# A change to a kernel

A Trainium2 kernel in raw Bass. Each change is traced through the code before it is run; then its result is given, and at the end why.

## The inputs

From the reference program:

~~~python
D_MODEL = 1024
BATCH = 1
SEQ = 512
DEPTH = 1
CHUNK = 64
Q_BLOCK = 128
MEM_TOKENS = 256
D_MIX = D_MODEL
RWKV_HEAD = 64
RWKV_WIDTH = D_MIX // 2
RWKV_HEADS = RWKV_WIDTH // RWKV_HEAD
DECAY_LORA = 64
AAA_LORA = 64
GATE_LORA = 128
RWKV_COLS = 3 * RWKV_WIDTH + DECAY_LORA + AAA_LORA + GATE_LORA
GN_EPS = 64e-5
DIFF_WIDTH = D_MIX - RWKV_WIDTH
DIFF_HEADS = 4
DIFF_VDIM = DIFF_WIDTH // DIFF_HEADS
DIFF_QKDIM = DIFF_VDIM // 2
DIFF_COLS = 3 * DIFF_WIDTH
D_IN_TOTAL = RWKV_COLS + DIFF_COLS
MEM_HEADS = 4
MEM_HEAD_DIM = D_MODEL // MEM_HEADS
D_FF = 4 * D_MODEL
RMS_EPS = 1e-5
NEG_INF = -1e30
DEPTH_2 = 2
HEAD_DIM = 128
EPS = 1e-6
N_HEADS_A = 4
A_WIDTH = N_HEADS_A * HEAD_DIM
IDX_HEADS = 8
IDX_DIM = 64
IDX_TOPK_MAX = 256
N_HEADS_B = 4
GLA_DK = 64
GLA_DV = 128
GLA_GATE_RANK = 16
GLA_TAU = 16.0
B_WIDTH = N_HEADS_B * GLA_DV
N_HEADS_C = 8
C_WIDTH = N_HEADS_C * HEAD_DIM
SB_QBLOCK = 128
ROPE_THETA = 500000.0
ROPE_FRACTION = 4
D_FF_2 = 4 * D_MODEL
def setup_inputs(seed=0):
    out = dict(first_inputs(seed))
    for name, value in second_inputs(seed + 1).items():
        if name != "x":
            out[name + "_2"] = value
    return out
def setup_inputs(seed=0):
    import zlib
    import numpy as np
    out = dict(_drawn_inputs(seed))
    spreads = {}
    factors = {'a0': 2.705,
     'k_k': 2.719,
     'lnx_b': 4.222,
     'norm_mem_w': 6.081,
     'norm_src_w': 4.614,
     'gq_a_2': 8.0,
     'gk_a_2': 8.0,
     'g_gla_2': 6.909,
     'gq_c_2': 8.0,
     'gk_c_2': 8.0}
    for name, (base, spread) in spreads.items():
        noise = np.random.default_rng([zlib.crc32(name.encode()), seed]).standard_normal(out[name].shape)
        drawn = base * np.exp(spread * noise) if base else spread * noise
        out[name] = __import__('jax').numpy.asarray(drawn.astype(out[name].dtype))
    for name, factor in factors.items():
        out[name] = (out[name] * factor).astype(out[name].dtype)
    return out
~~~

## The kernel

This version passes the check below. Parts that the changes do not touch are left out, as marked.

~~~python
from contextlib import ExitStack
import math
import numpy as np
import concourse.bass as bass
from concourse import mybir
F32 = mybir.dt.float32
F32R = mybir.dt.float32r
ACT = mybir.ActivationFunctionType
ALU = mybir.AluOpType
AX = mybir.AxisListType
LN_EXP = "natural_log_exp_and_others"
P = 128
S = 512
KT = 8
TT = S // P
# ... lines 16 to 51 left out
VECS = [("norm_mix", 8), ("norm_mem", 8), ("norm_src", 8), ("norm_mlp", 8), ("norm_final", 8),
        ("g_mix0", 8), ("g_ffn0", 8), ("g_mix1", 8), ("g_ffn1", 8),
        ("mu", 14), ("w0", 4), ("a0", 4), ("k_k", 4), ("k_a", 4), ("r_k", 4), ("lnx_w", 4), ("lnx_b", 4),
        ("lam", 4), ("subln", 1), ("gq_a", 1), ("gk_a", 1), ("gq_c", 1), ("gk_c", 1), ("g_gla", 1),
# ... lines 56 to 121 left out
        self.sems, self.own, self.n, self.latest = sems, own, {}, None
    def inc(self, name=None):
        name = name or self.own
        self.n[name] = self.n.get(name, 0) + 1
        self.latest = (self.sems[name], self.n[name])
        return self.sems[name], 1
def build(nc, x_d, mem_d, w_d, c_d, v_d, out_d):
    ctx = ExitStack()
    with ctx:
# ... lines 131 to 139 left out
        HN, (HNR,) = sb_both("HN", [P, KT, S])
# ... lines 141 to 143 left out
        NA = 64
        AR, AR_PARTS = sb_both("AR", [P, NA, S])
        C = sb("C", [P, N_CONST])
        V = sb("V", [P, N_VEC])
        SM = sb("SM", [P, 192])
        PB = [ctx.enter_context(nc.psum_tensor(f"PB{i}", [P, S], F32)) for i in range(8)]
        names = ["w_used", "w_round", "w_split", "x_hi", "x_lo", "vt_ev", "vt_tr", "hid_sq", "hid_hi", "half_h", "act_step",
                 "dve_step", "stage", "mem_in", "c_in", "c_rest", "v_in", "stored", "norm_h", "norm_sq", "norm_acc", "norm_ms",
                 "norm_rs", "norm_out", "sq_used", "fin_sq", "fin_used", "fin_rs1", "fin_ms2", "fin_rs2", "rs_ab", "rs_tok", "rs_tok_ev",
                 "ev_act", "ev_dve", "c_ev", "lora_in", "kk_sq", "bonus_in", "prep_mm", "prep_act", "prep_dve", "sig_ready",
                 "kkln_in", "kk_rs", "cs_ready", "exp_ready", "exp_used", "lam_in", "lam_mm", "lam_exp", "sc_mm", "sc_max",
                 "sc_exp", "prob", "tr_mm", "tr_ev", "pv_mm", "o_ev", "on_sq", "on_mm", "on_rs", "on_out", "ch_in", "ch_tr",
                 "ch_trev", "tu_mm", "tu_in", "aq_mm", "aq_ev", "bq_mm", "bq_ev", "l_in", "lv_x", "lv_xev", "lv_tu", "lv_tev",
                 "lv_uev", "p1_mm", "p1_ev", "ta_mm", "ta_ev", "w1_mm", "w1_ev", "g_ev", "sa_mm", "ys_mm",
# ... lines 158 to 164 stand in the diff
        slot_loaded = [ctx.enter_context(nc.semaphore(f"slot_loaded{i}")) for i in range(RING)]
        def cst(name, a=0, b=None):
            o, n = CO[name]
            return C[:, o + a:o + (n if b is None else b)]
        def vec(name, a=0, b=None):
            o, n = VO[name]
            return V[:, o + a:o + (n if b is None else b)]
        def sc(name):
            return cst("scalars", SC[name], SC[name] + 1)
        flat = AR[:, :, :].rearrange("p a n -> p (a n)")
        PW = S + 1
        PX = flat[:, 0:14 * PW].rearrange("p (m n) -> p m n", n=PW)
        LORA, GD, K0, R0, V0 = 0, 1, 2, 6, 10
        SIG, CS, AG, KK, BON, GT = (AR[:, a:a + 4, :] for a in (15, 19, 23, 27, 31, 35))
# ... lines 179 to 185 left out
        STEPS = {"diff": [(h, t) for h in range(4) for t in range(TT)],
                 "mem": [(h, t) for h in range(4) for t in range(TT)],
                 "A": [(h, t) for h in range(4) for t in range(TT)],
                 "C": [(h, t) for h in range(8) for t in range(TT)]}
# ... lines 190 to 213 left out
        AQ_, BQ_, TU_, X_, L_ = ((41, 43), (45, 47), (49, 21), 51, (52, 53))
        TOKA, TOKB, TOKK, TOKV = ([pk(a, 1, 128) for a in ab] for ab in ((54, 63), (55, 56), (57, 58), (59, 60)))
# ... lines 216 to 229 left out
        SPLITS = {"mix": [53, 54, 55, 56, 57, 59, 60, 58], "src": None, "out": range(24, 32), "mem": range(24, 32),
                  "mo": range(0, 8), "mlp0": range(48, 56), "ab": [34, 56, 57, 58, 59, 60, 61, 62],
                  "oab": range(18, 26), "mlp1": range(40, 48), "c": range(48, 56), "oc": range(8, 16),
                  "mlp2": range(40, 48)}
        ORDER = {"oab": (4, 5, 6, 7, 0, 1, 2, 3)}
# ... lines 235 to 237 left out
        def x_full(x, k):
            return MN[:, k, :] if x == "src" else MO[:, k, :] if x == "mo" else CQ[:, k, :] if x == "oc" else HN[:, k, :]
# ... lines 240 to 244 left out
        IQ, IK, MISC = AR[:, 0:4, :], AR[:, 4, :], AR[:, 47, :]
        QA, KA, VA = AR[:, 6:10, :], AR[:, 10:14, :], AR[:, 14:18, :]
        GQ, GK, GV, OG = AR[:, 18:20, :], AR[:, 20:22, :], AR[:, 22:26, :], AR[:, 26:30, :]
# ... lines 248 to 250 left out
        FLN, RS1, FMS, RSAB = AR[:, 41, :], AR[:, 42, :], AR[:, 43, :], AR[:, 63, :]
# ... lines 252 to 254 left out
        GQE, GKE, ATT = AR[:, 48:50, :], AR[:, 50:52, :], AR[:, 52:56, :]
# ... lines 256 to 258 left out
        GSQ = AR[:, 44:48, :]
# ... lines 260 to 265 left out
        VT = {"diff": 0, "mem": 4, "ab": 12, "c": 20}
        EV2 = 50
        EV3 = EV2 + 13
        QK_AT, V_AT = range(10, 26, 2), range(11, 26, 2)
        EVD = {i: n + 1 for n, i in enumerate([*range(5, 10), *QK_AT, *range(26, 30)])}
# ... lines 271 to 273 left out
        INDEX_STEPS = [(t, h) for t in range(1, TT) for h in range(8)]
# ... lines 275 to 314 left out
        def _(act):
# ... lines 316 to 321 left out
            def f(out, in_, func, **k):
                return act.activation(out, in_, func, **k)
# ... lines 324 to 335 left out
            def round_plane(x, k):
                f(x_hi(x, k), x_full(x, k), ACT.Copy).then_inc(*A.inc("x_hi"))
# ... lines 338 to 363 left out
            for p in range(4):
                act.wait_ge(sems["prep_mm"], p + 1)
                f(SIG[:, p, :], PB[4 + p][:, :], ACT.Sigmoid, bias=vec("w0", p, p + 1)).then_inc(*A.inc("prep_act"))
            for p in range(4):
                act.wait_ge(sems["prep_mm"], 4 + p + 1)
                f(AG[:, p, :], PB[4 + p][:, :], ACT.Sigmoid, bias=vec("a0", p, p + 1)).then_inc(*A.inc("prep_act"))
# ... lines 370 to 405 left out
            for i in range(len(steps) + PIPE + 2):
# ... lines 407 to 418 left out
                if 0 <= j < len(steps) and steps[j][1] == TT - 1:
# ... lines 420 to 425 left out
                if 0 <= j < len(steps) and steps[j][1] == TT - 1:
# ... lines 427 to 443 left out
            def y_evict(t):
                act.wait_ge(sems["y_mm"], t + 1)
                for c in range(2):
                    o = t * P + 64 * c
                    f(HN[:, 0:4, o:o + 64], PB[5 + c][:, 0:256].rearrange("p (a n) -> p a n", n=64), ACT.Copy).then_inc(*A.inc("y_ev"))
            for n in range(4):
                tokens_ev(0, n, (7, 3, 7, 5)[n])
            for t in range(TT):
# ... lines 452 to 471 left out
            y_evict(TT - 1)
            act.dma_start(MT, mem_d).then_inc(sems["mem_in"], 16)
            act.preload_act_table_set("natural_log")
            for p in range(4):
                act.wait_ge(sems["gn_c"], p + 1)
                f(SIG[:, p, :], HN[:, p, :], ACT.Square).then_inc(*A.inc("gn_sq"))
# ... lines 478 to 515 left out
            for i in range(len(steps) + PIPE):
# ... lines 517 to 524 left out
                if i >= PIPE:
# ... lines 526 to 529 left out
                    if t == TT - 1:
                        act.wait_ge(sems["o_ev"], i - PIPE + 1)
                        round_plane("mo", 2 * h)
                        round_plane("mo", 2 * h + 1)
                if i % 2 and i < 12:
                    mem_query(2 + i // 2)
            split_residual(N_MLP, "mlp0", lambda k: vec("norm_mlp", k, k + 1), RL, ACC)
# ... lines 537 to 546 left out
            for k in range(KT):
                act.wait_ge(sems["norm_h"], RES[N_FINAL] + k + 1)
                f(x_hi("ab", k), H[:, k, :], ACT.Copy, scale=GFM[:, k:k + 1]).then_inc(*A.inc("x_hi"))
# ... lines 550 to 552 left out
                f(FSQ2[:, k % 2, :] if k else ACC2, H[:, k, :], ACT.Square, scale=vec("norm_final", k, k + 1))\
# ... lines 554 to 561 left out
            act.wait_ge(*A.latest)
            f(FLN, FLN, ACT.Exp, scale=-0.5).then_inc(*A.inc("fin_rs2"))
            def token_rs(n):
                act.wait_ge(sems["rs_tok"], n + 1)
                f(RSTOK, PB[4][:, 0:TT], ACT.Copy).then_inc(*A.inc("rs_tok_ev"))
                act.wait_ge(*A.latest)
            def scaled_tokens(dst, bank):
                for t in range(TT):
                    ins = f(dst[:, tile(t)], PB[bank][:, tile(t)], ACT.Copy, scale=RSTOK[:, t:t + 1])
                ins.then_inc(*A.inc("ev_act"))
            def head_rstd(j, bank, out, done, nm, nr):
                act.wait_ge(sems[nm], j + 1)
                if j >= 2:
                    act.wait_ge(sems[done], j - 1)
# ... lines 576 to 582 stand in the diff
                    n = V_AT.index(i - 1)
                    act.wait_ge(sems["vt_tr"], VT["ab"] + n + 1)
                    scaled_tokens(v_plane(n), 2)
                if i < 5 or i in V_AT:
                    dst = IQ[:, i, :] if i < 4 else IK if i == 4 else v_plane(V_AT.index(i))
                    act.wait_ge(sems["w_used"], UNIT["i_q"] + i + 1)
                    f(dst, PB[i % 2][:, :], ACT.Copy).then_inc(*A.inc("ev_act" if i < 5 else "vt_ev"))
                if i == 26:
                    for n in range(2):
                        act.wait_ge(sems["ke_tr"], n + 1)
# ... lines 593 to 600 stand in the diff
                        f(GE[1][:, p, :], GE[0][:, p, :], ACT.Abs).then_inc(*A.inc())
                    act.wait_ge(*A.latest)
                    f(GE[1], GE[1], ACT.Exp, scale=-1.0).then_inc(*A.inc())
                    act.wait_ge(*A.latest)
                    f(GE[1], GE[1], ACT.Ln, bias=sc("one")).then_inc(*A.inc("gate_ln"))
                if 8 <= i < 12:
                    for n in range(6 * (i - 8), 6 * (i - 8) + 6):
                        w = (INDEX_STEPS[n][0] + 1) * P
                        act.wait_ge(sems["idx_mm"], n + 1)
                        if n >= 2:
                            act.wait_ge(sems["idx_acc"], n - 1)
                        f(RLU[:, n % 2, 0:w], PB[6 + n % 2][:, 0:w], ACT.Relu, scale=0.125).then_inc(*A.inc("idx_r"))
                if i in QK_AT:
                    j = QK_AT.index(i)
                    if j >= 2:
                        act.wait_ge(sems["a_mm"], j - 1)
                    act.wait_ge(sems["ev_dve"], EVD[i])
# ... lines 618 to 625 left out
                    act.wait_ge(*A.latest)
                    f(GE[l % 2], GE[l % 2], ACT.Exp, scale=-1.0 / 16).then_inc(*A.inc("lv_e"))
                if i == 12:
                    act.wait_ge(sems["g_ed"], 1)
                    f(GEB, GB, ACT.Exp, scale=1.0 / 16).then_inc(*A.inc("g_eb"))
                    f(GED, GED, ACT.Exp, scale=1.0 / 16).then_inc(*A.inc("g_ede"))
                if i == 28:
                    for h in range(4):
                        act.wait_ge(sems["go_mm"], h + 1)
                        f(GSQ[:, h, :], PB[4 + h][:, :], ACT.Square).then_inc(*A.inc("go_sq"))
            act.preload_act_table_set(LN_EXP)
            for h in range(4):
                act.wait_ge(sems["go_nm"], h + 1)
                f(GSQ[:, h, :], PB[2 + h % 2][:, :], ACT.Ln, scale=1.0 / P, bias=sc("eps2")).then_inc(*A.inc("go_ln"))
# ... lines 640 to 648 stand in the diff
                if i < len(steps):
                    w = (steps[i][1] + 1) * P
                    act.wait_ge(sems["sc_max"], b + i + 1)
                    if i >= 2:
                        act.wait_ge(sems["tr_mm"], b + i - 1)
                    f(APR[:, i % 2, 0:w], PB[i % 2][:, 0:w], ACT.Exp, bias=nmax(i), accum_out=psum_of(i))\
# ... lines 655 to 660 stand in the diff
                    f(HN[:, h, tile(t)], PB[3 + (i - PIPE) % 2][:, 0:P], ACT.Copy).then_inc(*A.inc("o_ev"))
                    if t == TT - 1:
                        act.wait_ge(sems["o_ev"], 16 + i - PIPE + 1)
                        round_plane("oab", h)
            split_residual(N_FFN0, "mlp1", lambda k: vec("g_ffn0", k, k + 1), RL, ACC)
            rstd(N_FFN0, "eps2")
            mlp(1)
            split_residual(N_MIX1, "c", lambda k: vec("g_mix1", k, k + 1), RL, ACC)
            rstd(N_MIX1, "eps2")
            act.preload_act_table_set(LN_EXP)
            steps = STEPS["C"]
            b = BASE["C"]
            def c_transposed(j):
                w = (steps[j][1] + 1) * P
# ... lines 675 to 683 left out
            for r in C_ROUNDS:
# ... lines 685 to 730 left out
                if r >= 3:
# ... lines 732 to 734 left out
                    if t == 2:
                        act.wait_ge(sems["o_ev"], 32 + r - 2)
                        round_plane("oc", h)
            split_residual(N_FFN1, "mlp2", lambda k: vec("g_ffn1", k, k + 1), RL, ACC)
# ... lines 739 to 741 left out
        def _(dve):
# ... lines 743 to 748 left out
            def tt(out, a, b, op):
                return dve.tensor_tensor(out, a, b, op)
            def stt(out, a, scalar, b, op0, op1):
                return dve.scalar_tensor_tensor(out, a, scalar, b, op0, op1)
# ... lines 753 to 762 left out
            def rest(x, k, n=None):
                dve.wait_ge(sems["x_hi"], SPLIT_NO[x] * KT + (k if n is None else n) + 1)
                tt(x_lo(x, k), x_full(x, k), x_hi(x, k).bitcast(F32), ALU.subtract).then_inc(*D.inc("x_lo"))
            def scale_out(n, src, w, width=S, x=None):
                dve.wait_ge(sems["norm_rs"], RS_DONE[n])
                for k in range(KT):
                    stt(x_full(x, k) if x else src(k), src(k), vec(w, k, k + 1), RS[:, 0:width], ALU.mult, ALU.mult)\
                        .then_inc(*D.inc("norm_out"))
                if x:
                    for k in range(KT):
                        rest(x, k)
# ... lines 774 to 782 left out
            def split_residual(n, unit, bank, x, w, sq, acc, per=1):
                base = SPLIT_NO[x] * KT
                for k in range(KT + 1):
# ... lines 786 to 788 left out
                    if k:
                        dve.wait_ge(sems["x_hi"], base + k)
                        stt(x_lo(x, k - 1), H[:, k - 1, :], w(k - 1), x_hi(x, k - 1).bitcast(F32), ALU.mult, ALU.subtract)\
# ... lines 792 to 797 left out
            def hidden(n, half):
                done = 32 * n + 16 * half
                up = UNIT[f"up{n}{'ab'[half]}"]
                if half == 0:
                    dve.wait_ge(sems["norm_rs"], RS_DONE[RSN[n]])
                for j in range(17):
                    if j < 16:
# ... lines 805 to 807 left out
                        stt(RL[:, j % 2, :], PB[j % 4][:, :], 0.0, RS, ALU.max, ALU.mult).then_inc(*D.inc("relu"))
# ... lines 809 to 822 left out
            tt(LAMP, vec("lam", 0, 2), vec("lam", 2, 4), ALU.mult).then_inc(*D.inc("lam_in"))
            ts(SUBW, vec("subln"), 0.8, None, ALU.mult).then_inc(*D.inc())
            ts(KA1, vec("k_a"), -1.0, 1.0, ALU.mult, ALU.add).then_inc(*D.inc())
            tt(GFM, vec("norm_final"), vec("g_mix0"), ALU.mult).then_inc(*D.inc())
# ... lines 827 to 835 left out
            def shift(m, name=None):
# ... lines 837 to 840 left out
                stt(cur, TMP[:, m % 2, :], vec("mu", m, m + 1), cur, ALU.mult, ALU.add).then_inc(*D.inc(name))
# ... lines 842 to 846 left out
            for p in range(4):
                ts(KK[:, p, :], PX[:, K0 + p, 1:PW], vec("k_k", p, p + 1), None, ALU.mult).then_inc(*D.inc())
# ... lines 849 to 853 left out
            for p in range(4):
                dve.wait_ge(sems["prep_act"], 4 + p + 1)
                ts(TMP[:, p % 2, :], AG[:, p, :], vec("k_a", p, p + 1), KA1[:, p:p + 1], ALU.mult, ALU.add).then_inc(*D.inc())
# ... lines 857 to 859 left out
                stt(BON[:, p, :], PX[:, R0 + p, 1:PW], vec("r_k", p, p + 1), PX[:, K0 + p, 1:PW], ALU.mult, ALU.mult)\
# ... lines 861 to 886 left out
            for i in range(len(steps) + PIPE + 2):
                if i < len(steps):
                    w = (steps[i][1] + 1) * P
                    dve.wait_ge(sems["sc_mm"], i + 1)
                    banks = [PB[4 + 2 * (i % 2)], PB[5 + 2 * (i % 2)]]
                    for pb in banks:
                        tt(pb[:, w - 64:w], pb[:, w - 64:w], cst("chunk_bias"), ALU.add).then_inc(*D.inc())
                    dve.wait_ge(*D.latest)
                    for m, pb in enumerate(banks):
                        rd(nmax(i, m), pb[:, 0:w], ALU.max, negate=True).then_inc(*D.inc("sc_max" if m else None))
                j = i - 1
                if 0 <= j < len(steps):
# ... lines 899 to 906 left out
                    stt(PR1[:, j % 2, 0:w], PR1[:, j % 2, 0:w], recip(j, 0), PR2[:, j % 2, 0:w], ALU.mult, ALU.add)\
                        .then_inc(*D.inc("prob"))
                j = i - PIPE - 1
                if 0 <= j < len(steps) and steps[j][1] == TT - 1:
                    h = steps[j][0]
                    dve.wait_ge(sems["on_rs"], h + 1)
                    stt(HN[:, 4 + h, :], PB[2 + h % 2][:, :], SUBW, OLN, ALU.mult, ALU.mult).then_inc(*D.inc("on_out"))
# ... lines 914 to 924 left out
            def decays(t):
                ech = ECH[:, :, 2 * t:2 * t + 2].unsqueeze(3).to_broadcast([P, 4, 2, 64])
                for src, dst in ((AG[:, :, tile(t)], BP), (PX[:, K0:K0 + 4, 1 + t * P:1 + (t + 1) * P], KP)):
                    tt(dst.rearrange("p a (c n) -> p a c n", n=64), src.rearrange("p a (c n) -> p a c n", n=64), ech, ALU.mult)\
                        .then_inc(*D.inc("ch_in"))
            def masked(t, name, plane, banks, mask):
                dve.wait_ge(sems[name + "_mm"], t + 1)
                for q in range(2):
                    tt(quads(AR[:, plane + q, :], 2), quads(PB[banks[q]][:, :], 2), pair_mask(mask), ALU.mult)\
                        .then_inc(*D.inc(name + "_ev"))
            def first_inverse(t):
                dve.wait_ge(sems["tu_mm"], t + 1)
                dst = [AR[:, TU_[t % 2]:TU_[t % 2] + 2, 256 * q:256 * q + 256].rearrange("p k (e n) -> p k e n", n=64) for q in range(2)]
                for q in range(2):
                    tt(dst[q], quads(PB[5 + q][:, :], 2), pair_mask("m_low0"), ALU.mult).then_inc(*D.inc())
                dve.wait_ge(*D.latest)
                for q in range(2):
                    tt(dst[q], eye24, dst[q], ALU.subtract).then_inc(*D.inc("tu_in"))
# ... lines 943 to 972 left out
            for t in range(TT):
# ... lines 974 to 1001 left out
            for p in range(4):
                dve.wait_ge(sems["gn_mm"], p + 1)
                stt(HN[:, p, :], PB[p][:, :], -1.0 / 64, HN[:, p, :], ALU.mult, ALU.add).then_inc(*D.inc("gn_c"))
# ... lines 1005 to 1008 left out
            for p in range(4):
                dve.wait_ge(sems["gn_rs"], p + 1)
                stt(HN[:, p, :], HN[:, p, :], vec("lnx_w", p, p + 1), SIG[:, p, :], ALU.mult, ALU.mult).then_inc(*D.inc())
            dve.wait_ge(*D.latest)
            for p in range(4):
                stt(HN[:, p, :], HN[:, p, :], vec("lnx_b", p, p + 1), BON[:, p, :], ALU.add, ALU.add).then_inc(*D.inc())
            dve.wait_ge(*D.latest)
            for p in range(4):
                tt(HN[:, p, :], HN[:, p, :], GT[:, p, :], ALU.mult).then_inc(*D.inc("mix_out"))
            for k in range(KT):
                rest("out", k)
# ... lines 1020 to 1022 left out
            for i in range(len(steps) + 1):
# ... lines 1024 to 1033 left out
                if j >= 0 and steps[j][1] == TT - 1:
                    rest("mo", 2 * steps[j][0])
                    rest("mo", 2 * steps[j][0] + 1)
            rest("mo", 6)
            rest("mo", 7)
            split_residual(N_MLP, "mem_o", lambda k: k % 4, "mlp0", lambda k: vec("norm_mlp", k, k + 1), RL, ACC)
            mlp(0)
            base = SPLIT_NO["ab"] * KT
            for k in range(KT + 1):
# ... lines 1043 to 1045 left out
                if k:
                    dve.wait_ge(sems["x_hi"], base + k)
                    stt(x_lo("ab", k - 1), H[:, k - 1, :], GFM[:, k - 1:k], x_hi("ab", k - 1).bitcast(F32), ALU.mult, ALU.subtract)\
# ... lines 1049 to 1060 left out
            tt(RSAB, RS1, FLN, ALU.mult).then_inc(*D.inc("rs_ab"))
            dve.wait_ge(*D.latest)
            tt(COSI, cst("cos_i"), RSAB, ALU.mult).then_inc(*D.inc())
            tt(SINI, cst("sin_i"), RSAB, ALU.mult).then_inc(*D.inc())
            dve.wait_ge(*D.latest)
            ts(GQS, vec("gq_a"), P ** -0.5, None, ALU.mult).then_inc(*D.inc())
            ts(GCS, vec("gq_c"), P ** -0.5, None, ALU.mult).then_inc(*D.inc())
            def rope(j):
                cos, sin = (COSI, SINI) if j < 5 else (cst("cos_a"), cst("sin_a"))
                x = rope_plane(j)
                dve.wait_ge(sems["rope_mm"], j + 1)
                tt(T1, PB[3][:, :], sin, ALU.mult).then_inc(*D.inc())
                tt(x, x, cos, ALU.mult).then_inc(*D.inc())
                dve.wait_ge(*D.latest)
                tt(x, x, T1, ALU.add).then_inc(*D.inc("rope_ev"))
            def evict(i):
                dst, s_ = ((MISC, 1.0) if i == 5 else (GQ[:, i - 6, :], 0.125) if i < 8 else (GK[:, i - 8, :], 1.0) if i < 10 else
                           (rope_plane(5 + QK_AT.index(i)), 1.0) if i in QK_AT else (OG[:, i - 26, :], 1.0))
                dve.wait_ge(sems["w_used"], UNIT["i_q"] + i + 1)
                stt(dst, PB[i % 2][:, :], s_, RSAB, ALU.mult, ALU.mult).then_inc(*D.inc("ev_dve"))
            def final_scale(k):
                stt(H[:, k, :], H[:, k, :], vec("norm_final", k, k + 1), RS1, ALU.mult, ALU.mult).then_inc(*D.inc())
            for j in range(5):
                if j >= 3:
                    evict(2 + j)
                rope(j)
                if j < 4:
                    final_scale(2 * j)
                    final_scale(2 * j + 1)
                if j == 4:
                    dve.wait_ge(sems["iw_tr"], 1)
                    ts(IW, PB[2][:, :].rearrange("p (t n) -> p t n", n=P)[:, :, 32:40], 8 ** -0.5, None, ALU.mult, None)\
                        .then_inc(*D.inc("iw_ev"))
            evict(7)
            for p in range(2):
                dve.wait_ge(sems["gate_mm"], p + 1)
                ts(GE[0][:, p, :], PB[4 + p][:, :], vec("b_gate", p, p + 1), None, ALU.add).then_inc(*D.inc("gate_in"))
            dve.wait_ge(sems["gate_ln"], 1)
            stt(GB, GE[0], 0.0, GE[1], ALU.min, ALU.subtract).then_inc(*D.inc())
# ... lines 1100 to 1104 left out
            def rel(l, dst):
                s = LEVELS[l]
                g = GB.rearrange("p a (g n) -> p (a g) n", n=2 * s)
                tt(dst.rearrange("p a (g n) -> p (a g) n", n=2 * s), g, g[:, :, s - 1:s].to_broadcast([P, 1024 // (2 * s), 2 * s]),
# ... lines 1109 to 1112 left out
            for n, (t, h) in enumerate(INDEX_STEPS):
                w = (t + 1) * P
                if n % 6 == 0 and n < 18:
                    evict(8 + n // 6)
# ... lines 1117 to 1119 left out
                else:
                    dve.wait_ge(*D.latest)
                    stt(SCORE[:, t, 0:w], RLU[:, n % 2, 0:w], IW[:, t, h:h + 1], SCORE[:, t, 0:w], ALU.mult, ALU.add)\
                        .then_inc(*D.inc("idx_acc"))
            dve.wait_ge(*D.latest)
            for t in range(1, TT):
# ... lines 1126 to 1131 left out
            def a_scale(j):
                x = rope_plane(5 + j)
                dve.wait_ge(sems["a_rs"], j + 1)
                stt(x, x, GQS if j < 4 else vec("gk_a"), RA[:, j % 2, :], ALU.mult, ALU.mult).then_inc(*D.inc("a_sc"))
# ... lines 1136 to 1145 left out
            def topk_end(t):
# ... lines 1147 to 1158 left out
                stt(EQ[:, 0:w], WORK[:, 0:w], NGT, EQ[:, 0:w], ALU.is_le, ALU.mult).then_inc(*D.inc())
# ... lines 1160 to 1163 left out
            rounds = [(t, n) for t in range(1, TT) for n in range(16)]
            for i in range(11, 27):
                if i in QK_AT or i == 26:
                    evict(i)
                if i in LEVEL_AT:
                    l = LEVEL_AT[i]
                    mask = cst("gla_mask", 7 * P, 8 * P) if l == 0 else cst("gla_mask", (l - 1) * P, l * P)
                    for x, n in enumerate(LEVEL_ORDER):
                        dve.wait_ge(sems["lvl_mm"], 4 * l + x + 1)
                        if l == 0:
                            dst, src = (v.rearrange("p (a n) -> p a n", n=P) for v in (ATT[:, n, :], PB[4 + n][:, :]))
                            tt(dst, src, mask.unsqueeze(1).to_broadcast([P, 4, P]), ALU.mult).then_inc(*D.inc("lvl_ev"))
                        else:
                            size = LEVELS[l]
                            dst, src = (v.rearrange("p (a g h n) -> p a g h n", a=4, h=2, n=size)[:, :, :, 1, :]
                                        for v in (ATT[:, n, :], PB[4 + n][:, :]))
                            some = mask.bitcast(mybir.dt.uint32).rearrange("p (g h n) -> p g h n", h=2, n=size)[:, :, 1, :]
                            dve.copy_predicated(dst, some.unsqueeze(1).to_broadcast([P, 4, 64 // size, size]), src)\
                                .then_inc(*D.inc("lvl_ev"))
                    if l < 7:
                        dve.wait_ge(sems["lv_e"], l + 1)
                        for dst, src, half in ((GQE, GQ, 1), (GKE, GK, 0)):
                            size = LEVELS[l + 1]
                            d_, s_, e_ = (v if l == 0 else v.rearrange("p a (g h n) -> p (a g) h n", h=2, n=size)[:, :, half, :]
                                          for v in (dst, src, GE[(l + 1) % 2]))
                            tt(d_, s_, e_, ALU.mult).then_inc(*D.inc("lv_in"))
                    else:
                        dve.wait_ge(sems["g_ede"], 1)
                        tt(GKE, GK, GED, ALU.mult).then_inc(*D.inc("ke_in"))
                        tt(GQE, GQ, GEB, ALU.mult).then_inc(*D.inc("ke_in"))
# ... lines 1194 to 1201 left out
                for t, n in rounds[3 * (i - 11):3 * (i - 11) + 3]:
                    topk_round(t, n)
            evict(27)
            for t in range(3):
                dve.wait_ge(sems["kv2_mm"], max(t + 1, 2))
                bank, o = (6, 256 * t) if t < 2 else (7, 0)
                dve.wait_ge(sems["g_eb"], 1)
                if t == 0:
                    dve.tensor_copy(GSH[:, 1, :], PB[bank][:, o:o + 256]).then_inc(*D.inc("sh_ev"))
                else:
                    dve.wait_ge(*D.latest)
                    for p in range(2):
                        e = t * P + P - 1
                        stt(GSH[:, t + 1, p * P:(p + 1) * P], GSH[:, t, p * P:(p + 1) * P], GEB[:, p, e:e + 1],
# ... lines 1216 to 1227 stand in the diff
                if i < len(steps):
                    h, t = steps[i]
                    w = (t + 1) * P
                    dve.wait_ge(sems["sc_mm"], BASE["A"] + i + 1)
                    pb = PB[i % 2]
                    if t == 0:
                        tt(pb[:, 64:P], pb[:, 64:P], cst("chunk_bias"), ALU.add).then_inc(*D.inc())
                    else:
                        tt(pb[:, 0:w], pb[:, 0:w], SCORE[:, t, 0:w], ALU.add).then_inc(*D.inc())
                    dve.wait_ge(*D.latest)
                    rd(nmax(i), pb[:, 0:w], ALU.max, negate=True).then_inc(*D.inc("sc_max"))
                if i:
                    j = i - 1
                    w = (steps[j][1] + 1) * P
                    dve.wait_ge(sems["sc_exp"], EXPB["A"] + j + 1)
# ... lines 1243 to 1252 stand in the diff
            mlp(1)
            split_residual(N_MIX1, "down1b", lambda k: 6 + k % 2, "c", lambda k: vec("g_mix1", k, k + 1), RL, ACC, 2)
            steps = STEPS["C"]
            def c_scale(c, h):
                x = (CQ, CK)[c][:, h, :]
                dve.wait_ge(sems["c_rs"], 2 * h + c + 1)
                stt(x, x, (GCS, vec("gk_c"))[c], CRS[:, c, :], ALU.mult, ALU.mult).then_inc(*D.inc("c_sc"))
            def c_evict(c, h):
                dve.wait_ge(sems["w_used"], UNIT["c_in"] + c_unit(h, c) + 1)
                tt((CQ, CK)[c][:, h, :], PB[2 + c][:, :], RS, ALU.mult).then_inc(*D.inc("c_ev"))
            def stick(i):
                t = steps[i][1]
                w = (t + 1) * P
                z = PB[4 + i % 3]
# ... lines 1267 to 1270 left out
                stt(la, z[:, 0:w], 0.0, nl, ALU.max, ALU.add).then_inc(*D.inc("c_nl"))
# ... lines 1272 to 1281 left out
            for r in C_ROUNDS:
# ... lines 1283 to 1291 left out
                if r >= 5 and r % 2:
                    rest("oc", (r - 5) // 2)
            rest("oc", 7)
            split_residual(N_FFN1, "out_c", lambda k: k % 4, "mlp2", lambda k: vec("g_ffn1", k, k + 1), RL, ACC)
# ... lines 1296 to 1300 left out
        def _(pe):
# ... lines 1302 to 1322 left out
            def first_pair(banks, x, u, width=S):
                def part(n, wi, xi, start=False, stop=False):
                    for k in range(KT):
                        if n == 0 and wi == 0:
                            pe.wait_ge(sems[("x_hi", "x_lo")[xi]], SPLIT_NO[x] * KT + k + 1)
                        ins = pe.matmul(PB[banks[n]][:, 0:width], (WH, WL)[wi][:, (u + n) % 2, tile(k)],
                                        (x_hi, x_lo)[xi](x, k)[:, 0:width], start=start and k == 0, stop=stop and k == KT - 1)
                    return ins
                take(banks[0])
# ... lines 1332 to 1334 left out
                take(banks[1])
# ... lines 1336 to 1350 left out
            def project(n, bank0, ev, x, first=True, width=S, banks=4, evbase=0, norm=None):
                for m in range(n):
                    u = unit[0]
                    b = (bank0 + m) % banks
                    if first == "unit":
                        if m == 0:
                            first_unit(b, x, u, norm)
                        else:
                            take(b)
                            product(PB[b][:, :], weights(u, u), planes_of(x)).then_inc(*T.inc("w_used"))
                    elif first and m == 0:
                        first_pair((b, (b + 1) % banks), x, u, width)
                    elif not first or m > 1:
                        take(b)
                        product(PB[b][:, 0:width], weights(u, u), planes_of(x, 0, width)).then_inc(*T.inc("w_used"))
                    unit[0] += 1
                    free[b] = (ev, evbase + m + 1)
            def to_tokens(bank, src, n, ev, tiles=TT):
# ... lines 1369 to 1397 left out
            def token_scale():
                take(4)
                for t in range(TT):
                    last = mm(PB[4][:, t:t + 1], (RSAB if unit[0] < UNIT["c_in"] else RS)[:, tile(t)], cst("ident", 0, 1))
# ... lines 1402 to 1413 left out
            project(14, 0, "ev_act", "mix")
            pe.wait_ge(sems["sig_ready"], 1)
            for p in range(4):
                prep(p, vec("dec_aaa_up", p * P, (p + 1) * P)[0:64], PX[0:64, LORA, 1:PW])
            for p in range(4):
                prep(4 + p, vec("dec_aaa_up", p * P, (p + 1) * P)[64:128], PX[64:128, LORA, 1:PW])
            for p in range(4):
                prep(8 + p, vec("g_up", p * P, (p + 1) * P), PX[:, GD, 1:PW])
            project(4, 14, "ev_act", "mix", first=False, evbase=14)
# ... lines 1423 to 1426 left out
            project(4, 18, "ev_act", "mix", first=False, evbase=18)
# ... lines 1428 to 1430 left out
            for m in range(5):
                if m < 4:
                    project(1, 22 + m, "vt_ev", "mix", first=False, evbase=VT["diff"] + m)
# ... lines 1434 to 1436 left out
            for i in range(len(steps) + PIPE + 1):
                j = i - PIPE - 1
                if 0 <= j < len(steps) and steps[j][1] == TT - 1:
# ... lines 1440 to 1467 left out
                if 0 <= j < len(steps):
# ... lines 1469 to 1477 left out
                    if t == TT - 1:
# ... lines 1479 to 1492 left out
            def chunk_products(t, name, banks, ev, *kinds):
                take(banks[0])
                take(banks[1])
                for e in range(4):
                    for k, (lhs, rhs, swap) in enumerate(kinds):
                        for c in range(2):
                            half = 1 - c if swap else c
                            for q in range(2):
                                r, o = slice(64 * q, 64 * q + 64), 256 * k + 64 * e
                                last = mm(PB[banks[q]][64 * half:64 * half + 64, o:o + 64], lhs(e, t)[r, 64 * c:64 * c + 64],
                                          rhs(e, t)[r, 64 * c:64 * c + 64])
                last.then_inc(*T.inc(name))
                free[banks[0]], free[banks[1]] = ev
# ... lines 1506 to 1632 left out
            for t in range(TT):
# ... lines 1634 to 1678 left out
            for p in range(4):
                mm(PB[p][:, :], cst("bd_ones"), HN[:, p, :]).then_inc(*T.inc("gn_mm"))
# ... lines 1681 to 1689 left out
            project(8, 0, "ev_act", "src", width=MEM, evbase=evb)
            project(8, 0, "norm_h", "out", evbase=RES[N_MEM])
            for m in range(9):
                if m < 8:
                    project(1, m, "vt_ev", "src", first=False, width=MEM, evbase=VT["mem"] + m)
# ... lines 1695 to 1699 left out
            project(2, 6, "ev_act", "mem", evbase=evb + 16, banks=8)
            steps = STEPS["mem"]
            b0 = BASE["mem"]
            for i in range(len(steps) + PIPE):
# ... lines 1704 to 1735 left out
                if i % 2 == 0 and i < 12:
                    project(1, 6 + i // 2 % 2, "ev_act", "mem", first=False, evbase=evb + 18 + i // 2, banks=8)
            project(8, 0, "norm_h", "mo", first="unit", evbase=RES[N_MLP])
            def mlp(n, nxt):
                x = f"mlp{n}"
                for half in range(2):
                    done = 32 * n + 16 * half
                    up, down = UNIT[f"up{n}{'ab'[half]}"], UNIT[f"down{n}{'ab'[half]}"]
                    def up_unit(i, j):
# ... lines 1745 to 1752 left out
                        elif half == 0:
# ... lines 1754 to 1760 left out
                    def down_unit(i, m, g):
# ... lines 1762 to 1767 left out
                        elif g == 0 and half:
# ... lines 1769 to 1777 left out
                        for m in range(2):
                            for g in range(2):
                                down_unit(i, m, g)
                unit[0] += 64
                for b in range(4):
                    free[b] = ("relu", 32 * (n + 1))
                for b in (6, 7):
                    free[b] = ("norm_h", RES[nxt] + KT)
            mlp(0, N_FINAL)
            def rope_mm(j):
                if j < 5:
                    pe.wait_ge(sems["ev_act"], EV2 + j + 1)
                else:
                    pe.wait_ge(sems["a_sc"], j - 4)
# ... lines 1792 to 1798 stand in the diff
                    project(1, i, "ev_act", "ab", first=False if i else "unit", evbase=EV2 + i, banks=2, norm=N_FINAL)
                else:
                    project(1, i, "ev_dve", "ab", first=False, evbase=EVD[i] - 1, banks=2)
# ... lines 1802 to 1809 stand in the diff
                        last = tr(PB[2][:, tile(t)], MISC[:, tile(t)])
                        if t == TT - 1:
                            last.then_inc(*T.inc("iw_tr"))
                    free[2] = ("iw_ev", 1)
                    for p in range(2):
                        take(4 + p)
                        mm(PB[4 + p][:, :], vec("gate_up", p * P, (p + 1) * P)[0:16], MISC[0:16, :]).then_inc(*T.inc("gate_mm"))
                        free[4 + p] = ("gate_in", p + 1)
                if 8 <= i < 12:
                    for n in range(6 * (i - 8), 6 * (i - 8) + 6):
                        t, h = INDEX_STEPS[n]
                        if n == 0:
                            pe.wait_ge(sems["rope_ev"], 5)
                        b = 6 + n % 2
                        r = slice(64 * (h % 2), 64 * (h % 2) + 64)
# ... lines 1825 to 1833 left out
                if i in LEVEL_AT:
# ... lines 1835 to 1837 left out
                    else:
                        pe.wait_ge(sems["ev_dve"], EVD[9])
# ... lines 1840 to 1851 left out
                if i - 2 in QK_AT:
                    rope_mm(5 + QK_AT.index(i - 2))
                if i - 1 in V_AT:
                    n = V_AT.index(i - 1)
                    to_tokens(2, lambda t: v_plane(n)[:, tile(t)], VT["ab"] + n, EV2 + 6 + n)
                if i == 26:
                    pe.wait_ge(sems["ke_in"], 2)
                    for n in range(2):
                        take(4 + n)
                        for e in range(4):
                            t, p = 2 * n + e // 2, e % 2
                            last = tr(PB[4 + n][:, tile(e)], GKE[:, p, tile(t)])
                            if e == 3:
                                last.then_inc(*T.inc("ke_tr"))
                        free[4 + n] = ("ke_ev", n + 1)
                if i == 27:
                    pe.wait_ge(sems["ev_act"], EV3)
                    for t in range(3):
                        if t == 0 or t == 2:
                            take(6 + t // 2)
                        pe.wait_ge(sems["ke_ev"], t // 2 + 1)
                        for h in range(4):
# ... lines 1874 to 1876 left out
                            if h == 3:
                                last.then_inc(*T.inc("kv2_mm"))
                    free[6] = free[7] = ("sh_ev", 3)
                if i == 28:
                    for h in range(4):
                        take(4 + h)
                        for t in range(TT):
# ... lines 1884 to 1886 left out
                    pe.wait_ge(sems["sh_ev"], 3)
                    for h in range(4):
                        r = slice(64 * (h % 2), 64 * (h % 2) + 64)
                        for t in range(1, TT):
                            last = mm(PB[4 + h][:, tile(t)], GSH[r, t, P * (h // 2):P * (h // 2) + P], GQE[r, h // 2, tile(t)],
                                      start=False, stop=True, skip_group_check=True)
                            if t == 3:
                                last.then_inc(*T.inc("go_mm"))
                        free[4 + h] = ("go_ev", h + 1)
            for h in range(4):
                pe.wait_ge(sems["go_sq"], h + 1)
                take(2 + h % 2)
                mm(PB[2 + h % 2][:, :], cst("ones"), GSQ[:, h, :]).then_inc(*T.inc("go_nm"))
                free[2 + h % 2] = ("go_ln", h + 1)
            pe.wait_ge(sems["rope_ev"], 13)
            steps = STEPS["A"]
            b0 = BASE["A"]
            for i in range(len(steps) + PIPE):
                if i < len(steps):
                    h, t = steps[i]
                    w = (t + 1) * P
                    b = i % 2
# ... lines 1909 to 1914 stand in the diff
                    take(2)
                    for k in range(steps[j][1] + 1):
                        last = tr(PB[2][:, tile(k)], APR[:, j % 2, tile(k)])
                        if k == steps[j][1]:
                            last.then_inc(*T.inc("tr_mm"))
                    free[2] = ("tr_ev", b0 + j + 1)
                j = i - PIPE
                if j >= 0:
                    h, t = steps[j]
                    pe.wait_ge(sems["tr_ev"], b0 + j + 1)
                    b = 3 + j % 2
                    take(b)
                    for k in range(t + 1):
                        last = mm(PB[b][:, 0:P], VA[:, h, tile(k)], APT[:, j % 2, tile(k)], start=k == 0, stop=k == t)
# ... lines 1929 to 1931 left out
            project(8, 0, "norm_h", "oab", first="unit", evbase=RES[N_FFN0])
# ... lines 1933 to 1948 left out
            for r in C_ROUNDS:
# ... lines 1950 to 1977 left out
                if r % 2 == 0 and hd < 8:
                    project(2, 2, "c_ev", "c", first=False if hd else "unit", evbase=2 * hd, norm=N_MIX1)
                if r % 2 and hd < 8:
                    c_norm(0, hd)
                if r % 2 and 1 <= r <= 15:
                    project(1, 2, "vt_ev", "c", first=False, evbase=VT["c"] + r // 2)
# ... lines 1984 to 1988 left out
            project(8, 0, "norm_h", "oc", first="unit", evbase=RES[N_FFN1])
# ... lines 1990 to 1997 left out
def stream(i):
# ... lines 1999 to 2001 left out
    ab = {}
    o = 0
    for name, n in (("qa", 512), ("ka", 512), ("va", 512), ("iq", 512), ("ik", 64), ("iw", 8),
                    ("qb", 256), ("kb", 256), ("vb", 512), ("g", 16), ("og", 512)):
        ab[name] = w_ab[:, o:o + n]
        o += n
    misc = np.zeros((w_ab.shape[0], P), w_ab.dtype)
    misc[:, 0:16], misc[:, 32:40] = ab["g"], ab["iw"]
    parts = {
# ... lines 2011 to 2014 left out
        "a_q": ab["qa"], "a_k": ab["ka"], "a_v": ab["va"], "i_q": ab["iq"],
        "i_k": np.concatenate([ab["ik"], ab["ik"]], 1), "misc": misc, "b_q": ab["qb"], "b_k": ab["kb"],
        "b_v": ab["vb"], "b_og": ab["og"], "out_ab": i["w_out_ab_2"][0],
        "c_in": np.concatenate([w_c[:, c * 1024 + h * P:c * 1024 + (h + 1) * P] for h, c in c_order], 1), "out_c": i["w_out_c_2"][0]}
    for n, (up, down) in enumerate(((i["w_up"][0], i["w_down"][0]), (i["w_up_2"][0], i["w_down_2"][0]),
                                    (i["w_up_2"][1], i["w_down_2"][1]))):
        f = up.shape[1] // 2
        for half in range(2):
            parts[f"up{n}{'ab'[half]}"] = up[:, half * f:(half + 1) * f]
            parts[f"down{n}{'ab'[half]}"] = down[half * f:(half + 1) * f]
# ... lines 2025 to 2028 left out
def vectors(i):
# ... lines 2030 to 2043 left out
    for name, key in (("w0", "w_decay0"), ("a0", "a0"), ("k_k", "k_k"), ("k_a", "k_a"), ("r_k", "r_k"),
                      ("lnx_w", "lnx_w"), ("lnx_b", "lnx_b"), ("subln", "subln_w"), ("gq_a", "gq_a_2"), ("gk_a", "gk_a_2"),
                      ("gq_c", "gq_c_2"), ("gk_c", "gk_c_2"), ("g_gla", "g_gla_2"), ("b_gate", "b_gate_2")):
# ... lines 2047 to 2071 left out
~~~

## The check

Each version is built for the chip and then run in the instruction-level simulator with its race detector on. The run must end, and the outputs must be finite and agree with the reference within bounds. A version can fail by a data race, a semaphore race, a deadlock, NaN or inf, wrong values, a read of memory that it has not written, or a refusal by the build. The simulator fills memory that was never written with NaN and refuses most reads of bytes that still belong to an earlier tile.

## Change 1, to the kernel above

~~~diff
--- before.py
+++ after.py
@@ -158,7 +158,7 @@
                  "sa_ev", "gu_mm", "y_mm", "y_ev", "gn_mm", "gn_c", "gn_sq", "gn_ln", "gn_rs", "mix_out", "relu", "mlp_a",
                  "rope_mm", "rope_ev", "iw_tr", "iw_ev", "gate_mm", "gate_in", "gate_ln", "gb_ready", "idx_mm", "idx_r",
                  "idx_acc", "a_sq", "a_mm", "a_rs", "a_sc", "lv_d", "lv_e", "lv_in", "lvl_mm", "lvl_ev", "g_eb", "g_ed",
-                 "gla_out", "g_ede", "ke_in", "ke_tr", "ke_ev", "kv2_mm", "sh_ev", "go_mm", "go_sq", "go_nm", "go_ln", "go_rs",
+                 "og_act", "gla_out", "g_ede", "ke_in", "ke_tr", "ke_ev", "kv2_mm", "sh_ev", "go_mm", "go_sq", "go_nm", "go_ln", "go_rs",
                  "go_ev", "c_sq", "c_nm", "c_rs", "c_sc", "c_rln", "c_abs", "c_exp", "c_l", "c_nl", "c_la", "c_prob"]
         sems = {n: ctx.enter_context(nc.semaphore(n)) for n in names}
         x_in = [ctx.enter_context(nc.semaphore(f"x_in{i}")) for i in range(KT // 2)]
@@ -576,7 +576,10 @@
                 f(out, PB[bank][:, :], ACT.Ln, scale=1.0 / P, bias=sc("eps2")).then_inc(*A.inc())
                 act.wait_ge(*A.latest)
                 f(out, out, ACT.Exp, scale=-0.5).then_inc(*A.inc(nr))
-            for i in range(30):
+            def gate(i):
+                act.wait_ge(sems["ev_dve"], EVD[i])
+                f(OG[:, i - 26, :], OG[:, i - 26, :], ACT.Silu).then_inc(*A.inc("og_act"))
+            for i in range(29):
                 if i == 10:
                     token_rs(0)
                 if i - 1 in V_AT:
@@ -593,8 +596,7 @@
                         f(GKT[:, 2 * n:2 * n + 2, :], PB[4 + n][:, :].rearrange("p (t n) -> p t n", n=256), ACT.Copy)\
                             .then_inc(*A.inc("ke_ev"))
                 if i >= 26:
-                    act.wait_ge(sems["ev_dve"], EVD[i])
-                    f(OG[:, i - 26, :], OG[:, i - 26, :], ACT.Silu).then_inc(*A.inc())
+                    gate(i)
                 if i == 7:
                     for p in range(2):
                         act.wait_ge(sems["gate_in"], p + 1)
@@ -640,9 +642,6 @@
             act.wait_ge(*A.latest)
             for h in range(4):
                 f(GSQ[:, h, :], GSQ[:, h, :], ACT.Exp, scale=-0.5).then_inc(*A.inc("go_rs"))
-            for h in range(4):
-                act.wait_ge(sems["gla_out"], h + 1)
-                round_plane("oab", 4 + h)
             steps = STEPS["A"]
             b = BASE["A"]
             for i in range(len(steps) + PIPE):
@@ -655,6 +654,12 @@
                         .then_inc(*A.inc("sc_exp"))
                 if 2 <= i < len(steps) + 2:
                     tr_evac("A", i - 2, steps[i - 2][1] + 1, 2)
+                if i == 2:
+                    gate(29)
+                if i == 3 or i == 4:
+                    for h in (2 * i - 6, 2 * i - 5):
+                        act.wait_ge(sems["gla_out"], h + 1)
+                        round_plane("oab", 4 + h)
                 if i >= PIPE:
                     h, t = steps[i - PIPE]
                     act.wait_ge(sems["pv_mm"], b + i - PIPE + 1)
@@ -1216,12 +1221,12 @@
                             PB[bank][:, o + p * P:o + (p + 1) * P], ALU.mult, ALU.add)\
                             .then_inc(*D.inc("sh_ev" if p else None))
             evict(28)
-            evict(29)
-            for h in range(4):
+            def gla_norm(h):
                 dve.wait_ge(sems["go_rs"], h + 1)
                 stt(HN[:, 4 + h, :], PB[4 + h][:, :], vec("g_gla"), GSQ[:, h, :], ALU.mult, ALU.mult).then_inc(*D.inc("go_ev"))
-            dve.wait_ge(*D.latest)
-            for h in range(4):
+            def gla_gate(h):
+                dve.wait_ge(sems["go_ev"], h + 1)
+                dve.wait_ge(sems["og_act"], h + 1)
                 tt(HN[:, 4 + h, :], HN[:, 4 + h, :], OG[:, h, :], ALU.mult).then_inc(*D.inc("gla_out"))
             steps = STEPS["A"]
             for i in range(len(steps) + 1):
@@ -1243,10 +1248,19 @@
                     dve.reciprocal(recip(j), psum_of(j)).then_inc(*D.inc())
                     dve.wait_ge(*D.latest)
                     ts(APR[:, j % 2, 0:w], APR[:, j % 2, 0:w], recip(j), None, ALU.mult).then_inc(*D.inc("prob"))
+                if i == 1:
+                    for h in range(4):
+                        gla_norm(h)
+                if i == 2:
+                    evict(29)
+                    for h in range(3):
+                        gla_gate(h)
+                if i == 3:
+                    gla_gate(3)
                 j = i - PIPE - 1
-                if i < 4:
-                    rest("oab", 4 + i, i)
-                elif j >= 0 and steps[j][1] == TT - 1:
+                if 4 <= i < 8:
+                    rest("oab", i, i - 4)
+                if j >= 0 and steps[j][1] == TT - 1:
                     rest("oab", steps[j][0], 4 + steps[j][0])
             rest("oab", 3, 7)
             split_residual(N_FFN0, "out_ab", lambda k: k % 4, "mlp1", lambda k: vec("g_ffn0", k, k + 1), RL, ACC)
@@ -1792,7 +1806,7 @@
                 take(3)
                 mm(PB[3][:, :], cst("rope_i" if j < 5 else "rope_a"), rope_plane(j)).then_inc(*T.inc("rope_mm"))
                 free[3] = ("rope_ev", j + 1)
-            for i in range(30):
+            for i in range(29):
                 if i in V_AT:
                     project(1, i, "vt_ev", "ab", first=False, evbase=VT["ab"] + V_AT.index(i), banks=2)
                 elif i < 5:
@@ -1802,8 +1816,8 @@
                 if i == 10:
                     pe.wait_ge(sems["rs_ab"], 1)
                     token_scale()
-                if 2 <= i < 7:
-                    rope_mm(i - 2)
+                if 3 <= i < 8:
+                    rope_mm(i - 3)
                 if i == 7:
                     pe.wait_ge(sems["ev_dve"], EVD[5])
                     for t in range(TT):
@@ -1909,6 +1923,8 @@
                     take(b)
                     mm(PB[b][:, 0:w], QA[:, h, tile(t)], KA[:, h, 0:w]).then_inc(*T.inc("sc_mm"))
                     free[b] = ("sc_exp", EXPB["A"] + i + 1)
+                if i == 1:
+                    project(1, 3, "ev_dve", "ab", first=False, evbase=EVD[29] - 1, banks=8)
                 if 2 <= i < len(steps) + 2:
                     j = i - 2
                     pe.wait_ge(sems["prob"], b0 + j + 1)
~~~

### Trace

1. The hunks in order:
   - Names: a semaphore `og_act` is added.
   - ACT: a helper `gate(i)` runs Silu on `OG[:, i-26, :]` with inc `og_act`, and the unit loop ends at 28.
   - ACT: the inline Silu becomes `gate(i)`.
   - ACT: the four `round_plane("oab", 4 + h)` calls before A are removed.
   - ACT: `gate(29)` is added at A trip 2, and the rounds at trips 3 and 4 (h 0,1 and 2,3).
   - DVE: `evict(29)` and the GLA norm and gate leave the place before A.
   - DVE: norms go to trip 1, `evict(29)` and gates 0-2 to trip 2, gate 3 to trip 3, and `rest("oab", 4..7)` to trips 4-7.
   - PE: the unit loop ends at 28.
   - PE: `rope_mm` for j 0-4 moves one unit later.
   - PE: unit 29 is projected at A trip 1 with start bank 3 and `banks=8`.

2. Rope shift. Could it stall DVE? `rope_mm(0)` runs at i=3 and `rope_mm(4)` at i=7.
   - DVE at j=3 runs `evict(5)`, then `rope(3)`. Unit 5 precedes `rope_mm(3)` at i=6, and that product's `take(3)` needs rope_ev 3, given by rope(2).
   - At j=4, `evict(6)` precedes `rope(4)`.
   - PE at i=7 takes bank 1, which evict(5) frees. It then issues `rope_mm(4)` and waits for ev_dve at EVD[5]=1.
   - The index product at i=8 waits for rope_ev 5, which rope(4) supplies.
   - No cycle appears here.

3. `og_act` counts. `gate(26..28)` gives 1, 2, 3 and `gate(29)` gives 4. Each waits on EVD[i], and `EVD` includes range(26, 30). `gla_gate(h)` waits for og_act h+1 and go_ev h+1. The wait on `go_ev` also covers the DVE read of HN just written by the norm, which the removed `D.latest` wait used to cover. The counts match.

4. Does the moved GLA work deadlock?
   - DVE trip 1 waits for go_rs 1..4, which ACT completes before A.
   - DVE trip 2 needs sc_mm 3 and sc_exp 2 (relative), then w_used of unit 29. PE issues unit 29 in trip 1, after score 1. Its `take(3)` waits on `("go_ln", 4)`, left by the go_nm loop, where `free[2 + h % 2]` for h=3 is bank 3. That increment comes before A on ACT.
   - ACT trip 2 does its exp, the `tr_evac` of step 0, then `gate(29)`, which DVE trip 2 feeds.
   - ACT trip 3 needs gla_out 1 and 2 from DVE trip 2. Trip 4 needs 3 and 4, given at DVE trips 2 and 3.
   - `rest("oab", 4, 0)` at DVE trip 4 needs the first x_hi of this split, from ACT trip 3. Trip 7 needs the fourth, from ACT trip 4.
   - The chain closes forwards, so it does not hang on the printed lines.

5. The `elif` became `if`. The value of PIPE is not printed. `2 <= i < len(steps) + 2` inside `range(len(steps) + PIPE)` is a useful bound only for PIPE above 2, and 3 suits the two-deep buffers. With 3, step 3 (t=3) falls to DVE trip 7, where `rest("oab", 0, 4)` follows `rest("oab", 7, 3)`. Its x_hi comes from ACT trip 6. Both rests now run, and none is lost.

6. Which bank does unit 29 use? In `project`, `b = (bank0 + m) % banks` = (3+0)%8 = 3. The product is written to `PB[3]`, and `free[3]` becomes ("ev_dve", EVD[29]). Does the eviction read bank 3? `evict(i)` reads `stt(dst, PB[i % 2][:, :], s_, RSAB, ALU.mult, ALU.mult)`. For i=29, i % 2 = 1, so it reads `PB[1]`. The diff has no hunk on `evict`, and its dst expression for 29 is `OG[:, 3, :]`. Before the change, `project(1, 29, ..., banks=2)` wrote bank 29 % 2 = 1 and the two agreed. Now writer and reader use different banks.

7. Contents of `PB[1]` at that read. A scores go to `b = i % 2`, so step 1 (w=256) wrote columns 0:256 of PB[1], DVE biased them, and ACT took the exp. Columns 256:512 keep unit 27's product. So OG head 3 would become Silu of scaled scores and old projection data, finite but unrelated to unit 29. That goes into `HN[:, 7, :]` and the output.

8. Is the read ordered against the next writer of PB[1]? Score step 3 writes `PB[1][:, 0:512]` after `take(1)`, with `free[1]` = ("sc_exp", EXPB["A"]+2). That increment is the exp of step 1 on ACT.
   - DVE trip 2 waits for the same exp, then does the reciprocal, the scaling of step 1, and `evict(29)`.
   - PE trip 2 waits for prob of step 0, made in DVE trip 1, and transposes it. PE trip 3 then issues score 3 straight after `take(1)`.
   - PE needs prob of step 1 only later in trip 3, and that increment itself precedes `evict(29)` on DVE.
   - The increment on ev_dve is awaited by PE only through `take(3)`, at the first `PV` into bank 3, trip PIPE. With PIPE at 3 or more this follows score 3.

   Hence nothing orders the DVE read of PB[1] before the PE write of all its columns. The Trainium skill's PSUM page states that a TensorE write and a VectorE access of one bank and quadrant at once are a collision, which hardware does not arbitrate. Both accesses span all quadrants. The wait on w_used for unit 29 orders only the earlier side, after score 1.

9. Could PIPE be 2 and close it? Then `take(3)` at trip 2 would wait for ev_dve of 29 before score 3, leaving only the wrong data of step 7. The loop bounds in step 5 speak against that.

10. Remaining place: the `ab` split. Unit 29 now reads x_hi and x_lo of "ab" during A, while `gla_norm` at DVE trip 1 writes `HN[:, 4:8, :]`. The sc_mm 2 wait there precedes the project. If x_lo("ab") lies in HN through HNR, this is a second unordered pair. The mapping of x_lo is left out, so it stays open. The APR and WORK planes against planes 56-62 are likewise left out.

11. Weighing. The certain fault is the bank mismatch: unit 29 lands in PB[3] and `evict(29)` takes PB[1]. It surfaces first as an unordered read of PB[1] against the score write of step 3, well before the output comparison could report wrong values. The forecast is a data race on PSUM bank 1, with wrong values behind it.

Verdict before the run: it fails with a data race (chance of passing: 3 in 100).

### Result

The version failed with a data race.

~~~text
RaceCondition: Single-core race (core 0)
WRITE(HN) without proper synchronization with prior op READ(HN_r0_49) which is PE instruction #6309, but this WRITE is only synchronized with PE instructions through #6300.
Prior Instruction I-14303 :  PE Matmult out=[dt.float32@PB3_set:[[512, 128], [1, 512]]] in=[dt.float32r@HN_r0_49_set+2048:[[4096, 128], [1, 512]], dt.float32r@WH_set+1536:[[2048, 128], [1, 128]]] start_tensor_calc=False stop_tensor_calc=False tile_size=(128, 128) tile_position=(0, 0) 
Current Instruction I-6500 : DVE TensorScalarPtr wait:S[go_rs]>=1 out=[dt.float32@HN_set+2048:[[4096, 128], [1, 512]]] in=[dt.float32@PB4_set:[[512, 128], [1, 512]], dt.float32@V_set+123:[[1406, 128], [1, 1]], dt.float32@AR_set+22528:[[32768, 128], [1, 512]]] op0=AluOpType.mult reverse0=False op1=AluOpType.mult reverse1=False apply_transpose=False is_tensor_scalar_addr=False is_scalar_tensor_tensor=True is_tensor_tensor_scan=False negate_second_output=False  update:S[go_ev]++1
~~~

## Trying a fix

DVE I-6500 writes HN at +2048, plane 4, waiting for go_rs 1. It is the first `gla_norm`. PE #6309 (I-14303) reads the same plane through HN_r0_49 into PB3: unit 29's product, `project(1, 3, ...)`. DVE is ordered only through #6300, likely score 1, whose sc_mm it awaited. Step 10 left this pair open. Formerly `evict(29)` awaited that unit's w_used before any norm; the hunk placing norms at trip 1 and `evict(29)` at trip 2 set it off. The norms need that wait first, so they belong in trip 2 behind `evict(29)`, before the gates; the projection stays deferred. Step 6's slip is separate and real: the product fills PB[3], the eviction reads PB[1]. Bank 3 is right for the reader, since bank 1 holds scores.

~~~diff
--- before.py
+++ after.py
@@ -1083,5 +1083,5 @@
                            (rope_plane(5 + QK_AT.index(i)), 1.0) if i in QK_AT else (OG[:, i - 26, :], 1.0))
                 dve.wait_ge(sems["w_used"], UNIT["i_q"] + i + 1)
-                stt(dst, PB[i % 2][:, :], s_, RSAB, ALU.mult, ALU.mult).then_inc(*D.inc("ev_dve"))
+                stt(dst, PB[3 if i == 29 else i % 2][:, :], s_, RSAB, ALU.mult, ALU.mult).then_inc(*D.inc("ev_dve"))
             def final_scale(k):
                 stt(H[:, k, :], H[:, k, :], vec("norm_final", k, k + 1), RS1, ALU.mult, ALU.mult).then_inc(*D.inc())
@@ -1249,9 +1249,8 @@
                     dve.wait_ge(*D.latest)
                     ts(APR[:, j % 2, 0:w], APR[:, j % 2, 0:w], recip(j), None, ALU.mult).then_inc(*D.inc("prob"))
-                if i == 1:
+                if i == 2:
+                    evict(29)
                     for h in range(4):
                         gla_norm(h)
-                if i == 2:
-                    evict(29)
                     for h in range(3):
                         gla_gate(h)
~~~

The w_used wait in `evict(29)` now precedes every norm, and the eviction reads the bank that unit 29 fills, which PV step 0 retakes only after ev_dve. No cycle appears: PV step 1 takes bank 4 after go_ev 1 from DVE trip 2, and gates keep their counts. The risk is left-out plane maps: APR or APT may overlay the `ab` split planes at 34 and 56 to 62, or GSQ, which now live longer. Chance of passing: 77 in 100.

The patched version passed the check.

The run confirms both hunks together: the norms behind `evict(29)`, and bank 3 for reader and writer. It proves neither alone, and the patched version was not run on a chip. It is a cure by order. The norms give up their place in trip 1; by the printed waits, `evict(29)` ahead of them in trip 1 would give the same order, but that was not run. The plane overlays feared in the forecast were a guess at left-out lines; the pass shows no fault there.

## Why change 1 failed

The rule is that a write to HN must be ordered after every earlier PE read of the planes it writes, reads through the rounded view included. Before the change the completion wait in `evict(29)` stood ahead of the norms.

The second fault has its own rule: an eviction must read the bank that its product fills.

A chip can give wrong values. The Trainium skill's architecture overview calls unsynchronised access to the same memory a real hazard, and unit 29 could multiply normed GLA values as its input. Not run.

The trace in hindsight. The trace forecast the class, a data race, but with a wrong leading cause. Step 11 put the first race on PB[1], the pair of step 8; its "It surfaces first as an unordered read of PB[1]" is false, since the message names HN.

Step 10 held the real pair, with the right trip and wait, but left it open and asked about "x_lo("ab")". The plane mapping is left out, and the view in the message is likely that `x_lo("ab")`.

Steps 6 and 7 found a real second fault, which the patched version removes by reading bank 3. The PB[1] race of step 8 follows from the printed waits if PIPE is at least 3, a value that steps 5 and 9 inferred; no run tested it. The doubt on HN is settled. The doubt of step 10 on the APR and WORK planes showed no fault in the passing run.

To carry over. When a projection is moved later, list each buffer it still reads, and check that every write that replaces those contents is ordered after its reads, for instance by a wait on its completion. Check also that the eviction names the bank the projection now writes.
